# A change to a kernel

A Trainium2 kernel in Tile. Each change is traced through the code before it is run; then its result is given, and at the end why.

## The inputs

From the reference program:

~~~python
D_MODEL = 1024
BATCH = 1
SEQ = 1024
DEPTH = 2
DEC_BATCH = 1
DEC_SEQ = 32
PAST_LEN = 256
CHUNK = 64
N_MIXERS = 2
N_RET_LAYERS = (DEPTH + 1) // 2
N_GLA_LAYERS = DEPTH // 2
RET_HEADS = 4
RET_DK = D_MODEL // RET_HEADS
RET_DV = 2 * D_MODEL // RET_HEADS
RET_QK = RET_HEADS * RET_DK
RET_V = RET_HEADS * RET_DV
ROPE_BASE = 10000.0
GLA_HEADS = 4
GLA_DK = D_MODEL // 2 // GLA_HEADS
GLA_DV = D_MODEL // GLA_HEADS
GLA_QK = GLA_HEADS * GLA_DK
GLA_V = GLA_HEADS * GLA_DV
GLA_GATE_RANK = 16
GLA_TAU = 16.0
D_FF = 2816
CONV_W = 3
EPS = 1e-6
kernel_name = "hybrid_retention_gla_convffn_step"
_drawn_inputs = setup_inputs
def setup_inputs(seed: int = 0) -> dict:
    key = jax.random.key(seed)
    ks = jax.random.split(key, 24)
    nrm = lambda k, shape, s: jax.random.normal(k, shape, dtype=jnp.float32) * s
    D = D_MODEL
    return {
        "x_prompt": nrm(ks[0], (BATCH, SEQ, D), 1.0),
        "x_sample": nrm(ks[1], (DEC_BATCH, DEC_SEQ, D), 1.0),
        "state_ret": nrm(ks[2], (N_RET_LAYERS, DEC_BATCH, RET_HEADS, RET_DK, RET_DV), 0.5),
        "state_gla": nrm(ks[3], (N_GLA_LAYERS, DEC_BATCH, GLA_HEADS, GLA_DK, GLA_DV), 0.5),
        "cache_conv": nrm(ks[4], (DEPTH, DEC_BATCH, CONV_W - 1, 2 * D_FF), 1.0),
        "norm_mix": 1.0 + nrm(ks[5], (DEPTH, D), 0.02),
        "norm_ffn": 1.0 + nrm(ks[6], (DEPTH, D), 0.02),
        "norm_final": 1.0 + nrm(ks[7], (D,), 0.02),
        "ret_w_in": nrm(ks[8], (N_RET_LAYERS, D, 2 * RET_QK + 2 * RET_V), D ** -0.5),
        "ret_gn_g": 1.0 + nrm(ks[9], (N_RET_LAYERS, RET_HEADS, RET_DV), 0.02),
        "ret_w_out": nrm(ks[10], (N_RET_LAYERS, RET_V, D), RET_V ** -0.5),
        "gla_w_in": nrm(ks[11], (N_GLA_LAYERS, D, 2 * GLA_QK + 2 * GLA_V + GLA_GATE_RANK), D ** -0.5),
        "gla_w_a2": nrm(ks[12], (N_GLA_LAYERS, GLA_GATE_RANK, GLA_QK), GLA_GATE_RANK ** -0.5),
        "gla_b_a": nrm(ks[13], (N_GLA_LAYERS, GLA_QK), 0.01),
        "gla_norm_g": 1.0 + nrm(ks[14], (N_GLA_LAYERS, GLA_HEADS, GLA_DV), 0.02),
        "gla_w_out": nrm(ks[15], (N_GLA_LAYERS, GLA_V, D), GLA_V ** -0.5),
        "ffn_w_up": nrm(ks[16], (DEPTH, D, 2 * D_FF), D ** -0.5),
        "ffn_conv_w": nrm(ks[17], (DEPTH, CONV_W, 2 * D_FF), CONV_W ** -0.5),
        "ffn_conv_b": nrm(ks[18], (DEPTH, 2 * D_FF), 0.01),
        "ffn_w_down": nrm(ks[19], (DEPTH, D_FF, D), D_FF ** -0.5),
    }
def setup_inputs(seed=0):
    import zlib
    import numpy as np
    out = dict(_drawn_inputs(seed))
    spreads = {}
    factors = {'norm_final': 2.859,
     'ret_gn_g': 3.52,
     'gla_b_a': 8.0,
     'gla_norm_g': 6.459,
     'ffn_conv_b': 5.482}
    for name, (base, spread) in spreads.items():
        noise = np.random.default_rng([zlib.crc32(name.encode()), seed]).standard_normal(out[name].shape)
        drawn = base * np.exp(spread * noise) if base else spread * noise
        out[name] = __import__('jax').numpy.asarray(drawn.astype(out[name].dtype))
    for name, factor in factors.items():
        out[name] = (out[name] * factor).astype(out[name].dtype)
    return out
~~~

## The kernel

This version passes the check below. Parts that the changes do not touch are left out, as marked.

~~~python
from contextlib import ExitStack
import numpy as np
import concourse.bass as bass
import concourse.tile as tile
from concourse import mybir
from concourse._compat import with_exitstack
F32 = mybir.dt.float32
F32R = mybir.dt.float32r
U32 = mybir.dt.uint32
AF = mybir.ActivationFunctionType
ALU = mybir.AluOpType
PSUM = bass.MemoryType.PSUM
# ... lines 13 to 16 left out
TS = 32
T = TP + TS
PAST = 256
CH = [(0, 352), (352, 352), (704, 352)]
TH = 264
CQ = [(c * TH, TH) for c in range(4)]
CM = [(0, 384), (384, 384), (768, 288)]
RH, RDK, RDV = 4, 256, 512
GH, GDK, GDV = 4, 128, 256
NF = 22
# ... lines 27 to 32 left out
def minors(c):
    c0, n = CM[c]
# ... lines 35 to 42 left out
def trunk_kernel(ctx: ExitStack, tc: tile.TileContext, io):
    nc = tc.nc
    V, S, G, PE = nc.vector, nc.scalar, nc.gpsimd, nc.tensor
# ... lines 46 to 61 left out
    xh, xl = [XA[:, j * KT * T:(j + 1) * KT * T].rearrange("p (k t) -> p k t", k=KT) for j in range(2)]
    R = bp.tile([P, T], F32, tag="R", name="R")
    rc = bp.tile([P, 12], F32, tag="rc", name="rc")
    gcol = const("gcol", [P, 5, KT])
    ones = cp.tile([P, P], F32, tag="ones", name="ones")
    V.memset(ones, 1.0)
    epsc = cp.tile([P, 1], F32, tag="epsc", name="epsc")
    V.memset(epsc, EPS)
    cnt = [0]
    def uid():
        cnt[0] += 1
        return cnt[0]
    def raw_tile(name):
        return wp.tile([P, D], F32, tag="raw", name=name, bufs=3)
    def w_tile(name):
        return wp.tile([P, D], F32R, tag="w", name=name, bufs=10)
    def load_w(src, dst=None, after=None, queue=nc.sync, raw=None):
        i = uid()
        behind = None
        if raw is None:
            raw = raw_tile(f"raw{i}")
        else:
            raw, behind = raw
        load = queue.dma_start(raw, src)
        if behind is not None:
            order(load, behind)
        hi, lo = dst or (w_tile(f"whi{i}"), w_tile(f"wlo{i}"))
        ins = S.copy(hi, raw), V.tensor_tensor(lo, raw, hi.bitcast(F32), op=ALU.subtract)
        if after is not None:
            for a, b in zip(ins, after):
                if b is not None:
                    order(a, b)
        return hi, lo
    ahead, x_end, split_last, puts, turn_after = {}, [None], [None], [], []
    snap_after = [None]
    puts_after, wsl_last, behind, x_cast, split_cast = [None], [None], {}, [None], [None]
    def preload(*keys):
        for k in keys:
            ahead[k] = load_w(io[k[0]][k[1:]])
    def weights(*key, after=None):
        return ahead.pop(key) if key in ahead else load_w(io[key[0]][key[1:]], None, after)
    def proj(ps, w, c0, n):
        hi, lo = w
        for kt in range(KT):
            k = slice(kt * P, kt * P + P)
            rh = xh[:, kt, c0:c0 + n]
            PE.matmul(ps, hi[:, k], rh, start=kt == 0, stop=False)
            PE.matmul(ps, hi[:, k], xl[:, kt, c0:c0 + n], start=False, stop=False)
            mm = PE.matmul(ps, lo[:, k], rh, start=False, stop=kt == KT - 1)
        return mm
    sqb = [2]
    def sumsq(ss, kt, src, n, on_dve=False):
        def square(dst):
            if on_dve:
                V.tensor_tensor(dst, src, src, op=ALU.mult)
            else:
                S.activation(dst, src, AF.Square)
# ... lines 119 to 125 stand in the diff
            square(sq[:, :n])
            eng = V if kt % 2 == 0 else G
            eng.tensor_tensor(s_[:, :n], s_[:, :n], sq[:, :n], op=ALU.add)
    def split_x(idx, src, kt, c0, n):
        g = gcol[:, idx, kt:kt + 1]
        ins = S.activation(xh[:, kt, c0:c0 + n], src, AF.Copy, scale=g)
        V.scalar_tensor_tensor(xl[:, kt, c0:c0 + n], src, g, xh[:, kt, c0:c0 + n].bitcast(F32),
                               op0=ALU.mult, op1=ALU.subtract)
        return ins
    last_r = [None]
    def rsqrt(r_, t_, m_):
        if table[0] is None:
            S.activation(t_, m_, AF.Sqrt)
            V.reciprocal(r_, t_)
        else:
            order(S.activation(t_, m_, AF.Ln), table[0])
            last_r[0] = S.activation(r_, t_, AF.Exp, scale=-0.5)
            order(last_r[0], table[0])
        V.tensor_tensor(t_, r_, r_, op=ALU.mult)
        V.scalar_tensor_tensor(t_, t_, -0.5, m_, op0=ALU.mult, op1=ALU.mult)
        return V.scalar_tensor_tensor(r_, t_, 1.5, r_, op0=ALU.add, op1=ALU.mult)
    def rms_a(ss, c, ps, again=False, after=None):
        i = uid()
        if again and c == 2:
            for s_ in ss:
                G.tensor_copy(s_[:, 288:384].rearrange("p (j t) -> p j t", j=3),
                              s_[:, 256:288].unsqueeze(1).to_broadcast([P, 3, TS]))
        for m in range(3):
            for s_ in ss:
                mm = PE.matmul(ps[:, m:m + 1], s_[:, m * P:m * P + P], ones[:, 0:1],
                               start=s_ is ss[0], stop=s_ is ss[-1])
                if after is not None:
                    order(mm, after)
        tm = nps[0].tile([P, 2, 3], F32, tag="tm", name=f"tm{i}", bufs=2)
        m_, t_ = tm[:, 0], tm[:, 1]
        r_ = rc[:, 3 * c:3 * c + 3]
        V.tensor_scalar(m_, ps[:, 0:3], 1.0 / D, EPS, op0=ALU.mult, op1=ALU.add)
        rsqrt(r_, t_, m_)
        dg = nps[0].tile([P, 3, P], F32, tag="dg", name=f"dg{i}", bufs=1)
        V.tensor_tensor(dg, ident.unsqueeze(1).to_broadcast([P, 3, P]),
                        r_.unsqueeze(2).to_broadcast([P, 3, P]), op=ALU.mult)
        return dg
    def rms_b(dg, c, ps, copy=True):
        c0, n = CM[c]
        mm = PE.matmul(ps[:, :n], ones, dg.rearrange("p m t -> p (m t)")[:, :n], start=True, stop=True)
        if copy:
            S.copy(R[:, c0:c0 + n], ps[:, :n])
        return mm
    table, last_silu = [None], [None]
    def silu(a):
        last_silu[0] = S.activation(a, a, AF.Silu)
        return last_silu[0]
    def ln_exp_table(after):
        table[0] = S.preload_act_table_set("natural_log_exp_and_others")
        if after is not None:
            order(table[0], after)
    joined, row_end = [], []
    def rms_row(ss, c0, n, ps, after=None, join=False):
        i = uid()
        if join:
            joined[:] = [G.tensor_tensor(ss[0][:, :n], ss[0][:, :n], ss[1][:, :n], op=ALU.add)]
            ss = ss[:1]
        ps = ps[:, :n]
        for j, s_ in enumerate(ss):
            mm = PE.matmul(ps, ones, s_[:, :n], start=j == 0, stop=j == len(ss) - 1)
            if not join:
                joined[:] = [mm]
            if after is not None:
                order(mm, after)
        m_ = nps[0].tile([P, 384], F32, tag="dg", name=f"rm{i}", bufs=1)[:, :n]
        t_ = nps[0].tile([P, 384], F32, tag="sq", name=f"rt{i}", bufs=2)[:, :n]
        r_ = R[:, c0:c0 + n]
        if table[0] is None:
            ins = V.tensor_scalar(m_, ps, 1.0 / D, EPS, op0=ALU.mult, op1=ALU.add)
            rsqrt(r_, t_, m_)
            return ins
        order(S.activation(t_, ps, AF.Ln, scale=1.0 / D, bias=epsc), table[0])
        last_r[0] = S.activation(r_, t_, AF.Exp, scale=-0.5)
        order(last_r[0], table[0])
        squared = S.activation(t_, r_, AF.Square)
        order(squared, table[0])
        ins = V.tensor_scalar(m_, ps, 1.0 / D, EPS, op0=ALU.mult, op1=ALU.add)
        V.scalar_tensor_tensor(t_, t_, -0.5, m_, op0=ALU.mult, op1=ALU.mult)
        row_end[:] = [V.scalar_tensor_tensor(r_, t_, 1.5, r_, op0=ALU.add, op1=ALU.mult), squared]
        return ins
    def new_ss(depth=1):
        return [nps[0].tile([P, 384], F32, tag="ss", name=f"ss{uid()}", bufs=2 * depth) for _ in range(2)]
    def sample_x(pl):
        xs = pl.tile([P, KT, P], F32R, tag="xs", name=f"xs{uid()}")
        for j in range(4):
            S.copy(xs[:, :, j * TS:j * TS + TS], (xh if j < 3 else xl)[:, :, TP:T].bitcast(F32))
        return xs
    def value_rows(ps, w, t0, xs, x):
        for kt in range(KT):
# ... lines 220 to 226 left out
            if kt:
                PE.matmul(ps[:3 * TS], xs[:, kt, 0:3 * TS], lo, start=False, stop=False)
            PE.matmul(ps, xs[:, kt], hi, start=kt == 0, stop=kt == KT - 1)
            if kt == 0:
                PE.matmul(ps[:3 * TS], xs[:, kt, 0:3 * TS], lo, start=False, stop=False)
    def stack_left(dst, src, scale):
        a, b, c, d = [dst[j:j + TS] for j in range(0, P, TS)]
# ... lines 234 to 237 left out
    def stack_v(dst, ps, r_):
        l = slice(2 * TS, 3 * TS)
# ... lines 240 to 250 left out
    def x_sums(X, x1, x2, plain=True, spare=None):
        lo, hi = slice(0, 4), slice(4, 8)
        b11, b21, b12, b22 = x1[:, lo], x1[:, hi], x2 and x2[:, lo], x2 and x2[:, hi]
        def split(o, v):
            def run():
                x_cast[0] = S.copy(X[o][:, 0], v)
                return V.tensor_tensor(X[o][:, 1], v, X[o][:, 0].bitcast(F32), op=ALU.subtract)
# ... lines 258 to 269 left out
    def seven(X, wsrc, sm, snap_room, begin, put, first):
# ... lines 271 to 343 left out
        def product(f, s, i, after):
# ... lines 345 to 352 left out
            if bank not in d:
                d[bank] = sm("pu")
            ps = d[bank][:, :TH]
            wh, wl = W[f][m]
            x = X[s][m]
# ... lines 358 to 387 left out
    scr_x = io["scr_x"]
# ... lines 389 to 413 left out
    def retention():
        es = ExitStack()
        qkp = es.enter_context(pool("qkp"))
        XP = XA.rearrange("p (c f j k t) -> p c f j k t", c=4, f=2, j=2, k=4)
# ... lines 418 to 452 left out
        def value_weights(h, after=(None, None)):
# ... lines 454 to 458 left out
        for h in range(RH):
# ... lines 460 to 462 left out
            qs = rp.tile([P, 2, 2, TS], F32, tag="qs", name=f"qs{uid()}", bufs=2)
            def before(m):
                i = uid()
                t0 = m * P
                L = P if m < 8 else TS
# ... lines 468 to 533 left out
                if m == 2 and h == 0:
                    for j in range(4):
                        for f in range(2):
                            S.copy(xs[:, 4 * f:4 * f + 4, j * TS:j * TS + TS].rearrange("p k (c t) -> p k c t", c=4),
# ... lines 538 to 540 left out
            def output(ctx):
# ... lines 542 to 582 left out
                def norm(sm, after=None, i=i, on=on, L=L, t0=t0, h=h, sg=sg, kept=kept):
                    pt = sm(f"pt{i}").rearrange("p (e t) -> p e t", e=4)
# ... lines 585 to 647 left out
    def ret_in(XP, qk_tile, cs, decays):
# ... lines 649 to 655 left out
        def sm(name):
            return pp.tile([P, 512], F32, tag="ps", name=f"{name}{uid()}", bufs=8)
# ... lines 658 to 661 left out
        X = [{1: XP[:, 2 * s, 0], 2: XP[:, 2 * s, 1], 5: XP[:, 2 * s + 1, 0], 3: XP[:, 2 * s + 1, 1]}
             for s in range(2)]
        def more(s, tile_):
            X[s].update(zip((6, 7, 4), [tile_[:, o * 8 * TH:(o + 1) * 8 * TH].rearrange(
# ... lines 666 to 705 left out
        def row(c, xms, after, behind=None):
# ... lines 707 to 709 left out
            for j in range(n):
                src, L = (xm[c][:, j + 2 - n], P) if n == 2 or j else (xms[:TS], TS)
# ... lines 712 to 717 left out
            ps = sm("pn")
            for j, (o, k, L, i0) in enumerate(((0, at, P, 0), (P, at + 1, P, 0), (2 * P, 0, TS, 8 * c))):
# ... lines 720 to 726 left out
        def parts(c, after=None):
# ... lines 728 to 731 left out
        def plain(j, c, ds=(0, 1), after=None):
            for d in ds:
                ps = sm("pj")[:, :TH]
# ... lines 735 to 746 left out
                elif c == 3:
                    last.append(lambda j=j, d=d, ps=ps: S.copy(qk0[c][:, j, d], ps))
# ... lines 749 to 751 left out
        held, last = [], []
# ... lines 753 to 759 left out
        def sums(s):
            x1, x2 = xr[2 * s], xr[2 * s + 1]
            a, b = x_sums(X[s], x1, x2, False)
# ... lines 763 to 796 left out
        weight_sums, product, weight_steps = seven(X, wsrc, sm, lambda: room("sn"), begin, put, {})
        V.memset(rr, 1.0)
        xms = w_tile("xms").bitcast(F32)
        warm = sm("pw")
# ... lines 801 to 808 left out
        nc.sync.dma_start(xms[:TS], io["xM_s"])
# ... lines 810 to 818 left out
        plain(1, 0, after=mm)
# ... lines 820 to 825 left out
        before = end[0]
# ... lines 827 to 836 left out
        plain(1, 2, after=mm)
# ... lines 838 to 844 left out
        for f in last:
# ... lines 846 to 886 left out
    def gla(closers):
# ... lines 888 to 894 left out
        def groups_of(c):
            return [(0, 3, P)] if c < 2 else [(0, 2, P), (2, 3, TS)]
        def qk_products(h, c):
            c0, n = CM[c]
# ... lines 899 to 906 left out
        def qk_out(c, ps):
            c0, n = CM[c]
# ... lines 909 to 914 left out
        def gate(h, c):
            c0, n = CM[c]
# ... lines 917 to 922 left out
            t2 = t384(g1, "t2", bufs=1)
            V.tensor_scalar(t2[:, :n], pz[:, :n], ba[:, h:h + 1], 0.0, op0=ALU.add, op1=ALU.min)
            expln(t1[:, :n], t1[:, :n], AF.Exp, scale=-1.0)
            expln(t1[:, :n], t1[:, :n], AF.Ln, bias=1.0)
            V.tensor_tensor(t2[:, :n], t2[:, :n], t1[:, :n], op=ALU.subtract)
            b = t384(g1, "b")
            V.tensor_tensor_scan(b[:, :n], smask[:, :n], t2[:, :n], 0.0, op0=ALU.mult, op1=ALU.add)
            return b
        def project(h, c):
            if (h, c) == (0, 1):
                qk = qk_out(c, qk_products(h, c))
                return gate(h, c), *qk
            b = gate(h, c)
            return b, *qk_out(c, qk_products(h, c))
        def weigh(h, c, bqk):
            b, q, k = bqk
            c0, n = CM[c]
            X = {}
            for s in LEVELS:
                ncol = n if s <= 16 else n // 128 * 128
                bv = b[:, :ncol].rearrange("p (m s) -> p m s", s=2 * s)
                nblk = ncol // (2 * s)
                x = t384(g1, f"x{s}")
                dv = xv = x[:, :ncol].rearrange("p (m s) -> p m s", s=2 * s)
                G.tensor_tensor(dv, bv, bv[:, :, s - 1:s].to_broadcast([P, nblk, 2 * s]), op=ALU.subtract)
                expln(dv[:, :, :s], dv[:, :, :s], AF.Exp, scale=-1.0 / TAU)
                expln(dv[:, :, s:], dv[:, :, s:], AF.Exp, scale=1.0 / TAU)
                kq = k[:, :ncol].rearrange("p (m s) -> p m s", s=2 * s)
                qq = q[:, :ncol].rearrange("p (m s) -> p m s", s=2 * s)
                for ins in (V.tensor_tensor(xv[:, :, :s], dv[:, :, :s], kq[:, :, :s], op=ALU.mult),
                            V.tensor_tensor(xv[:, :, s:], dv[:, :, s:], qq[:, :, s:], op=ALU.mult)):
                    if masked[0] is not None:
                        order(ins, masked[0])
                    elif s <= 16:
                        order(ins, features[2])
                X[s] = x
            e = t384(g1, "e", bufs=1)
            expln(e[:, :n], b[:, :n], AF.Exp, scale=1.0 / TAU)
            ins = V.tensor_tensor(e[:, :n], e[:, :n], q[:, :n], op=ALU.mult)
            order(ins, features[2] if masked[0] is None else masked[0])
            qh = t384(g2, "qh", F32R, 2)
            ql = t384(g2, "ql", F32R, 2)
            S.copy(qh[:, :n], e[:, :n])
            ins = V.tensor_tensor(ql[:, :n], e[:, :n], qh[:, :n].bitcast(F32), op=ALU.subtract)
            if masked[0] is not None:
                order(ins, masked[0])
            eL = g2.tile([P, 3], F32, tag="eL", name=f"eL{uid()}", bufs=2)
            kd = t384(g1, "kd", bufs=1)
            for mi, (o, t0, L) in enumerate(minors(c)):
                G.tensor_tensor(kd[:, o:o + L], b[:, o:o + L],
                                b[:, o + L - 1:o + L].to_broadcast([P, L]), op=ALU.subtract)
                expln(eL[:, mi:mi + 1], b[:, o + L - 1:o + L], AF.Exp, scale=1.0 / TAU)
            expln(kd[:, :n], kd[:, :n], AF.Exp, scale=-1.0 / TAU)
            V.tensor_tensor(kd[:, :n], kd[:, :n], k[:, :n], op=ALU.mult)
            return q, k, X, qh, ql, kd, eL
        def scores(h, c, w):
            q, k, X, qh, ql, kd, eL = w
            mins = minors(c)
# ... lines 981 to 996 stand in the diff
                first_mask[0] = masked[0] = V.tensor_tensor(Av[:L, m0:m1, :L], pa[:L, m0:m1, :L],
                                            dmask[:L, :L].unsqueeze(1).to_broadcast([L, m1 - m0, L]), op=ALU.mult)
            for l0 in range(0, len(LOW), 2):
                pl = pp.tile([P, 2, 3, P // 2], F32, tag="lv", name=f"pl{uid()}", bufs=2)
# ... lines 1001 to 1010 stand in the diff
                        masked[0] = V.copy_predicated(
                            Av[:L, m0:m1, :L].rearrange("p m (b t) -> p m b t", t=2 * s)[:, :, :, s:],
                            lmask[:L, li, :L // 2].rearrange("p (b t) -> p b t", t=s).unsqueeze(1).to_broadcast(
                                [L, M, B, s]),
                            p_[:L, m0:m1, :L // 2].rearrange("p m (b t) -> p m b t", t=s))
            if c == 1:
                second_mask[0] = masked[0]
            pkt = pp.tile([P, 3, P], F32, tag="lv", name=f"pkt{uid()}", bufs=2)
            for mi, (o, t0, L) in enumerate(mins):
                PE.transpose(pkt[:L, mi], kd[:, o:o + L], ident)
            Ahv, Alv, khv, klv = [t384(g2, t, F32R, 2).rearrange("p (m i) -> p m i", i=P)
                                  for t in ("Ah", "Al", "kh", "kl")]
            for m0, m1, L in groups:
                if L == TS:
                    stack_left(Ahv[:, m0, :L], Av[:L, m0, :L], 1.0)
                    stack_left(khv[:, m0], pkt[:L, m0], 1.0)
                    continue
                S.copy(Ahv[:L, m0:m1, :L], Av[:L, m0:m1, :L])
                V.tensor_tensor(Alv[:L, m0:m1, :L], Av[:L, m0:m1, :L], Ahv[:L, m0:m1, :L].bitcast(F32),
                                op=ALU.subtract)
                S.copy(khv[:L, m0:m1], pkt[:L, m0:m1])
                V.tensor_tensor(klv[:L, m0:m1], pkt[:L, m0:m1], khv[:L, m0:m1].bitcast(F32),
                                op=ALU.subtract)
            return Ahv, Alv, qh, ql, khv, klv, eL
        wv = {}
        state = {}
        def mix(h, c, u, late):
            Ah, Al, qh, ql, kh, kl, eL = u
            c0, n = CM[c]
            mins = minors(c)
            groups = groups_of(c)
            if c == 0:
                wv[h] = [load_w(io["w_gv"][h, t], None, (None, second_mask[0])) for t in range(2)]
                if h == GH - 1:
                    preload(("w_gg", 0), ("w_gg", 1))
                state[h] = None
            if (h, c) == units[-1]:
                oraw = w_tile(f"oraw{uid()}").bitcast(F32)[:, :3 * GDV].rearrange(
                    "p (m e) -> p m e", m=3)
            else:
                oraw = g2.tile([P, 3, GDV], F32, tag="oraw", name=f"oraw{uid()}", bufs=2)
            ss = g2.tile([P, 3, 4], F32, tag="gss", name=f"gss{uid()}", bufs=2)
            vs = {}
            def split_state(st, tag):
                sh = g2.tile([P, GDV], F32R, tag=f"gSh{tag}", name=f"gSh{uid()}", bufs=1 if tag else 2)
                sl = g2.tile([P, GDV], F32R, tag=f"gSl{tag}", name=f"gSl{uid()}", bufs=1)
                S.copy(sh, st)
                V.tensor_tensor(sl, st, sh.bitcast(F32), op=ALU.subtract)
                return sh, sl
            if c == 2:
                st = g2.tile([P, GDV], F32, tag="gSi", name=f"gS{uid()}")
                nc.sync.dma_start(st, io["state_gla"][h])
                s_in = st, *split_state(st, "i")
            def value(mi):
                o, t0, L = mins[mi]
                m = t0 // P
                pv = pp.tile([P, GDV], F32, tag="v", name=f"pv{uid()}", bufs=2)
                def wpart(kt):
# ... lines 1069 to 1072 left out
                if t0 >= TP:
                    stack_v(vh, pv, rc[:, 8:9])
                    vs[mi] = vh, None
# ... lines 1076 to 1080 left out
                vs[mi] = vh, vl
            def attend(mi):
                o, t0, L = mins[mi]
                vh, vl = vs[mi]
# ... lines 1085 to 1090 left out
                if samp:
                    PE.matmul(pu, kh[:, mi], vh, start=True, stop=True)
                else:
                    PE.matmul(pu, kh[:, mi], vh, start=True, stop=False)
                    PE.matmul(pu, kl[:, mi], vh, start=False, stop=False)
                    PE.matmul(pu, kh[:, mi], vl, start=False, stop=True)
                sn = g2.tile([P, GDV], F32, tag="gS", name=f"gS{uid()}", bufs=2)
                if cross:
                    V.scalar_tensor_tensor(sn, st, eL[:, mi:mi + 1], pu, op0=ALU.mult, op1=ALU.add)
# ... lines 1100 to 1106 left out
                if samp:
                    PE.matmul(po[:L], Ah[:, mi, :L], vh, start=True, stop=False)
                else:
                    PE.matmul(po, Ah[:, mi], vh, start=True, stop=False)
                    PE.matmul(po, Al[:, mi], vh, start=False, stop=False)
                    PE.matmul(po, Ah[:, mi], vl, start=False, stop=not cross)
# ... lines 1113 to 1116 left out
                S.activation(oraw[:L, mi], po[:L], AF.Square, accum_out=ss[:L, mi, 0:1])
                S.copy(oraw[:L, mi], po[:L])
# ... lines 1119 to 1126 left out
            def scaled():
                for m0, m1, L in groups:
# ... lines 1129 to 1139 left out
                    for mi in range(m0, m1):
                        V.tensor_scalar(oraw[:L, mi], oraw[:L, mi], ss[:L, mi, 2:3], None, op0=ALU.mult)
            def store(lv, room):
                for e in range(2):
                    pt = lv("pt")[:, :3 * P].rearrange("p (m i) -> p m i", m=3)
                    for mi, (o, t0, L) in enumerate(mins):
                        PE.transpose(pt[:, mi, :L], oraw[:L, mi, e * P:e * P + P], ident[:L, :L])
# ... lines 1147 to 1155 left out
        def gates_in(c):
            c0, n = CM[c]
            ps = pp.tile([P, 512], F32, tag="pj", name=f"pa{c0}", bufs=2)
# ... lines 1159 to 1197 left out
        tails.append(lambda sm: store[1](sm, lambda: w_tile(f"ot{uid()}").bitcast(F32)))
        es.close()
    scr_h = io["scr_h"]
    tails = []
    def run_tails(sm):
        while tails:
            tails.pop()(sm)
# ... lines 1205 to 1207 left out
    class Down:
        def __init__(self, nk, wsrc, hsrc, chunks, res, sm, keep, hold):
            self.nk, self.wsrc, self.hsrc, self.chunks, self.res, self.sm = nk, wsrc, hsrc, chunks, res, sm
# ... lines 1211 to 1216 left out
        def early(self, kt, after=None):
# ... lines 1218 to 1269 left out
        def run(self, room, evict, norm_a, norm_b, done, nxt=(), nxt_sums=lambda: None, pre=None):
            self.room = room
            nk, sm, keep = self.nk, self.sm, self.keep
            todo, ss, last = [], None, None
# ... lines 1274 to 1277 left out
            for c, (c0, n) in enumerate(self.chunks):
# ... lines 1279 to 1292 left out
                def mm(i, nt):
                    if nt not in ps:
                        ps[nt] = sm("pd")
# ... lines 1296 to 1301 left out
                for i, kt in enumerate(kts):
# ... lines 1303 to 1309 left out
                    if c == 0 and i == 3:
                        run_tails(sm)
# ... lines 1312 to 1319 left out
                    if c == 0 and i < 2 and self.banks:
                        if i == 0:
                            left = sm("pt")
                            ps.update({nt: sm("pd") for nt in range(KT - 1)})
# ... lines 1324 to 1349 left out
                    if i < J:
                        for nt in range(KT - 1):
                            mm(i, nt)
                        if i == J - 1:
                            dg[0] = self.rm = norm_a(c - 1, prev)
                            if pre is not None:
                                pre(last)
                    else:
# ... lines 1358 to 1366 left out
                        todo.extend(done(c - 1, last))
                last = xr
            return ss, todo, xr
    def ffn_up(l, X, fc, sm):
        cw, cc, cst, room = fc
        U, last_put = {}, [None]
        def put(f, j, s, half, op, t, b):
            u = U[f][:, j]
            t0 = (2 * s + half) * TH
            parts = [(2 + t0, 0, TH)] if t0 + TH <= TP else [(2 + t0, 0, TP - t0), (TP + 4, TP - t0, TS)]
# ... lines 1377 to 1383 left out
        def edges(f):
            u = U[f]
            ins = [G.memset(u[:, :, 0:2], 0.0)]
            ins += [G.tensor_copy(u[:, j, TP + 2:TP + 4], cc[:, j * NF + f]) for j in range(2)]
# ... lines 1388 to 1390 left out
        weight_sums, product, weight_steps = seven(X, lambda f: (io["w_up"][l, f], io["w_up"][l, NF + f]), sm,
                                     lambda: room("sn"), begin, put, FIRST)
        def conv(f):
            u, c = U.pop(f), room("c").rearrange("p (j t) -> p j t", j=2)
            for j in range(2):
                nt = j * NF + f
# ... lines 1397 to 1405 left out
            nc.sync.dma_start(scr_h[f, :, 0:TP], c[:, 0, 0:TP])
            nc.sync.dma_start(scr_h[f, :, TP:T], c[:, 0, TP + 2:T + 2])
        seq = [(k + 0.35 * (k == 10), 0, k) for k in range(7 * NF)]
        seq += [(k + 7.1 if k < 2 else 9.9 + 0.1 * k if k < 7 else max(k + 3.5, 7.3 + 0.6 * k), 1, k)
                for k in range(7 * NF)]
        at = {(0, 1, 6): (0, 1, 5), (1, 0, 3): (0, 1, 4), (1, 0, 4): (0, 1, 6), (1, 0, 5): (0, 1, 6), (2, 0, 0): (1, 0, 4)}
        def go(todo, early, after):
            ends = {}
            for n, (_, s, k) in enumerate(sorted(seq)):
                f, i = divmod(k, 7)
                if s == 0 and i == 2 + (f == 1) and 0 < f < NF - 1:
                    weight_sums(f + 1, (lo, row_end[1], lo) if f == 1 else None)
                if s == 0 and f == NF - 1 and i in (3, 6):
# ... lines 1419 to 1439 left out
                    order(split_cast[0], hi)
                    edges(1)
                if s == 1 and i == 6:
                    conv(f)
            nc.sync.dma_start(io["o_conv"][l], cst)
        return lambda: weight_sums(0), go
    def rooms(**rings):
        at = dict.fromkeys(rings, 0)
        def room(name):
            home, offs, size = rings[name]
            o = offs[at[name] % len(offs)]
            at[name] += 1
            return home[:, o:o + size]
        return room
    def ring(o, size, bufs, home):
        return home, [o + i * size for i in range(bufs)], size
    def second(l, scr, wg, wo, gncol, ntile, nxt):
        last = l == 1
        idx = 2 * l + 1
        es, en = ExitStack(), ExitStack()
        nps[0] = en.enter_context(pool(f"n{l}", side="right"))
        fp = es.enter_context(pool(f"f{l}", side="right"))
        pp = es.enter_context(pool(f"pps{l}", space=PSUM))
        def sm(name):
            return pp.tile([P, 512], F32, tag="ps", name=f"{name}{uid()}", bufs=8)
        cw = fp.tile([P, NUP, 4], F32, tag="cw", name=f"cw{l}")
        nc.sync.dma_start(cw, io["convp"][l])
        cc = fp.tile([P, NUP, 2], F32, tag="cc", name=f"cc{l}")
        nc.sync.dma_start(cc, io["cache"][l])
        cst = fp.tile([P, NUP, 4], F32, tag="cst", name=f"cst{l}")
        HR = fp.tile([P, 6 * TH], F32, tag="hr", name=f"HR{l}")
        ear = ExitStack()
        AR = ear.enter_context(pool(f"ar{l}", side="right")).tile([P, 16 * TH + 4 * (T + 4)], F32, tag="AR", name=f"AR{l}")
        ex = ExitStack()
        XH = ex.enter_context(pool(f"xh{l}")).tile([P, 16 * TH], F32R, tag="XH", name=f"XH{l}")
        XB = ex.enter_context(pool(f"xb{l}")).tile([P, 32 * TH], F32R, tag="XB", name=f"XB{l}")
        if wg:
            gn = fp.tile([P, ntile], F32, tag="gn", name=f"gn{l}")
            nc.sync.dma_start(gn, gncol)
            gt = rooms(o=ring(0, T, 3, AR), sg=ring(3 * T, T, 3, AR), t=(XB, [8 * TH + 4 * D, 0], 6 * TH))
            hg = [XH[:, q * 8 * TH:(q + 1) * 8 * TH].rearrange("p (k j t) -> p k j t", k=4, j=2) for q in range(2)]
            d1s[l].groups.update({(0, q): h for q, h in enumerate(hg)})
            for f in range(ntile):
                w = weights(wg, f)
                o, sg = gt("o"), gt("sg")
                nc.sync.dma_start(o, scr[f])
                for c, (c0, n) in enumerate(CH):
                    ps = sm("pg")
                    proj(ps[:, :n], w, c0, n)
                    V.tensor_tensor(sg[:, c0:c0 + n], ps[:, :n], R[:, c0:c0 + n], op=ALU.mult)
                run_tails(sm)
                silu(sg)
                V.scalar_tensor_tensor(sg, o, gn[:, f:f + 1], sg, op0=ALU.mult, op1=ALU.mult)
                t = gt("t").rearrange("p (c j t) -> p c j t", c=3, j=2)
                sv = sg.rearrange("p (c t) -> p c t", c=4)
                for h, l_, v in ((hg[f // 4][:, f % 4, 0], hg[f // 4][:, f % 4, 1], sv[:, 0]),
                                 (t[:, :, 0], t[:, :, 1], sv[:, 1:])):
                    S.copy(h, v)
# ... lines 1498 to 1504 stand in the diff
                         hq=ring(0, 8 * TH, 2, XH))
            def droom(name):
                v = rest(name)
                return (v[:, :D], v[:, D:]) if name == "kw" else v
            def evict(c, nt, a, ps, ss):
                ins = V.tensor_tensor(a, a, ps, op=ALU.add)
                sumsq(ss, nt, a, TH)
                c0, n = CQ[c]
                if nt % 2:
                    def store(x=d1.xr, behind=d1.asked):
                        order(G.dma_start(scr_x[:, nt - 1:nt + 1, c0:c0 + n], x[:, nt - 1:nt + 1]), behind)
                    if nt < KT - 1:
                        store()
                    else:
                        stores.append(store)
                return ins
            def norm(c, ss, after=None):
                ins = rms_row(ss, *CQ[c], sm("pn"), after, c < 3)
                stores.pop()(behind=joined[0])
                return ins
            first, stores = [], []
            def pre(xr, dst=None):
                for kt in range(KT):
                    ins = S.activation((xr if dst is None else dst)[:, kt], xr[:, kt], AF.Copy,
                                       scale=gcol[:, idx, kt:kt + 1])
                    if dst is None:
                        order(ins, last_r[0])
            def done(c, xr, spare=None):
                c0, n = CQ[c]
                def scale(k):
                    def run(behind=None):
                        a = xr[:, k:k + 4]
                        ins = V.tensor_tensor(a, a, R[:, c0:c0 + n].unsqueeze(1).to_broadcast([P, 4, n]), op=ALU.mult)
                        if behind is not None:
                            order(ins, behind)
                    return run
                if c % 2 == 0:
                    first.append(xr)
                    a, b = x_sums(X[c // 2], xr, None)
                    return [scale(0), a, scale(4), b]
                a, b = x_sums(X[c // 2], first[-1], xr, True, spare)
                return [scale(0)] + a + [scale(4)] + b
            d1 = d1s[l]
            d1.sm = sm
            if l == 0:
                d1.homes = {k: (XA[:, o * 8 * TH:], 1) for k, o in ((3, 2), (8, 3), (9, 4), (10, 5), (11, 6))}
                d1.homes.update({2: (XA[:, 7 * 8 * TH:], 2), 4: (XB, 2)})
                d1.spare = HR
            uroom = rooms(u=(AR, [16 * TH, 16 * TH + 2 * (T + 4)], 2 * (T + 4)), sn=ring(0, TH, 6, HR),
                          c=ring(0, 2 * (T + 2), 1, AR))
            sums, go = ffn_up(l, X, (cw, cc, cst, uroom), sm)
            ss, todo, xr = d1.run(droom, evict, norm, None, done, (), sums, pre)
            later(todo, len(todo))
            o = 16 * TH + 2 * (T + 4)
            gx = AR[:, o:o + 8 * TH].rearrange("p (k t) -> p k t", k=KT)
            go([lambda after: (norm(3, ss, after), pre(xr, gx))] + done(3, gx, xr[:, 0:4]), down.early, d1.last_mm)
        def second_room(dp):
            rest = rooms(xr=ring(0, KT * 384, 2, AR), hr=ring(0, 384, 4, HR), sq=ring(KT * 768, 384, 6, AR))
            def room(name):
                if name == "kw":
                    v = dp.tile([P, 2, D], F32R, tag="kw", name=f"kw{uid()}", bufs=3)
                    return v[:, 0], v[:, 1]
                if name in ("hh", "hl"):
                    return dp.tile([P, 384], F32R, tag=name, name=f"{name}{uid()}", bufs=6)
                return rest(name)
            return room
        if last:
            ln_exp_table(last_silu[0])
            with pool("db") as dp:
                final_phase(down, second_room(dp), sm)
            ear.close()
            es.close()
            en.close()
            return
        ln_exp_table(last_silu[0])
        gc = ExitStack()
        gla_constants(gc.enter_context(pool("gc")))
        held = []
        with pool("db") as dp:
            def evict(c, nt, a, ps, ss):
                c0, n = CM[c]
                V.tensor_tensor(a, a, ps, op=ALU.add)
                def rest():
                    split_x(2, a, nt, c0, n)
                    sumsq(ss, nt, a, n)
                    nc.sync.dma_start(scr_x[:, nt, c0:c0 + n], a)
                held.append(rest)
                while held and (c < 2 or nt == KT - 1):
                    held.pop(0)()
            ss, todo, xr = down.run(second_room(dp), evict,
                                    lambda c, ss: rms_a(ss, c, sm("pn")), lambda c, dg: rms_b(dg, c, sm("pr")),
                                    lambda c, xr: [], nxt)
        def tail(sm):
            rms_b(rms_a(ss, 2, sm("pn"), True), 2, sm("pr"))
        tails.append(tail)
        ear.close()
        es.close()
        gla([en.close])
        gc.close()
    def final_phase(down, room, sm):
        def scale_g(a, nt):
            return S.activation(a, a, AF.Copy, scale=gcol[:, 4, nt:nt + 1])
        squares = []
        def evict(c, nt, a, ps, ss):
            V.tensor_tensor(a, a, ps, op=ALU.add)
            n = a.shape[1]
            if c < 2:
                sumsq(ss, nt, a, n)
                scale_g(a, nt)
                return
            sq = (ss[nt] if nt < 2 else room("sq"))[:, :n]
            squares.append(sq)
            S.activation(sq, a, AF.Square)
            if 0 < nt < KT - 2:
                V.tensor_tensor(squares[0], squares[0], sq, op=ALU.add)
# ... lines 1620 to 1628 stand in the diff
        def done(c, xr):
            return [lambda kt=kt: scale(c, xr, kt) for kt in range(0, KT, 2)]
        down.by_tile = 3
        ss, todo, xr = down.run(room, evict, norm, None, done)
        norm(2, squares[0:1] + squares[6:])
        for nt in range(KT - 2, KT):
            order(scale_g(xr[:, nt], nt), row_end[1])
        for kt, m in ((0, 2), (2, 2), (4, 2), (6, 1), (7, 1)):
            scale(2, xr, kt, m)
    d1s = [Down(16, lambda k: io["w_ro"][k], None, CQ, io["xT"], None, range(5, 8), 4),
           Down(8, lambda k: io["w_go"][k], None, CQ, scr_x, None, range(0, 3), 3)]
    d1s[0].gsrc = lambda c, q: io["scr_hr"][c, q]
    d1s[1].gsrc = lambda c, q: io["scr_hg"][c - 1, q]
    d1s[0].kts = {c: [5, 6, 7, 4, 2, 3, 0, 1] + list(range(8, 16)) for c in range(1, 4)}
    d1s[1].stay, d1s[1].kts = True, {3: [3, 0, 1, 4, 5, 6, 7, 2]}
    d1s[0].banks = (0, 1, 2, 3), (4, 5, 6, 7)
    retention()
    second(0, None, None, "w_ro", None, 16, [("w_gqk", 0, 0), ("w_gqk", 0, 1)])
    second(1, scr_og, "w_gg", "w_go", io["ggn"], 8, [])
def _quarters(a):
    n, m = TP // 4, TS // 4
    return np.concatenate([a[..., s] for c in range(4)
                           for s in (slice(c * n, c * n + n), slice(TP + c * m, TP + c * m + m))], -1)
def _constants():
    f = np.float32
    e = (-np.arange(128, dtype=f) / f(128.0)).astype(np.float64)
    inv = np.power(10000.0, e).astype(f)
    pos = np.concatenate([np.arange(TP), PAST + np.arange(TS)]).astype(f)
    ang = (inv[:, None] * pos[None, :]).astype(f).astype(np.float64)
    c = {"cos": _quarters(np.cos(ang).astype(f)), "sin": _quarters(np.sin(ang).astype(f))}
    i = np.arange(P)
    rmask = np.zeros((P, RH, P), np.float64)
    rcol = np.zeros((P, RH, 4), np.float64)
    for h in range(RH):
        g = GAMMA[h]
        rmask[:, h, :] = np.where(i[:, None] <= i[None, :], RDK ** -0.5 * g ** (-(i[:, None] + 1.0)), 0.0)
        rcol[:, h, 0] = g ** (127.0 - i) * RDK ** -0.5
        rcol[:, h, 1] = np.where(i < TS, g ** np.maximum(31.0 - i, 0.0), 0.0) * RDK ** -0.5
        rcol[:, h, 2] = g ** (i + 1.0)
        rcol[:, h, 3] = g ** (2.0 * (i + 1.0))
    c["rmask"] = rmask.astype(f)
    c["rcol"] = rcol.astype(f)
    c["ident"] = np.eye(P, dtype=f)
    j, q = i[:, None], i[None, :]
    def level(s):
        return (j // (2 * s) == q // (2 * s)) & (j % (2 * s) < s) & (q % (2 * s) >= s)
    c["dmask"] = ((j == q) | level(64) | level(32) | level(16)).astype(f)
    c["lmask"] = np.stack([level(s)[:, i % (2 * s) >= s] for s in LOW], 1).astype(np.uint32)
    sm = np.ones((P, 384), f)
    sm[:, ::P] = 0.0
    c["smask"] = sm
    return c
def _layout(inp):
    a = {k: np.asarray(v) for k, v in inp.items()}
    asc = np.ascontiguousarray
    def ktiles(w):
        n = w.shape[1] // P
# ... lines 1686 to 1718 left out
    d["w_down"] = asc(a["ffn_w_down"].reshape(2, NF, P, D))
# ... lines 1720 to 1732 left out
_SCRATCH = {"scr_hg": (3, 2, P, 4, 2, TH), "scr_x5": (2, P, 2, 4, TH), "scr_q": (RH - 1, 4, P, 2, 2, TH), "scr_sg": (16, P, T),
            "scr_hr": (4, RH, P, 4, 2, TH), "scr_og": (8, P, T), "scr_h": (NF, P, T), "scr_x": (P, KT, T)}
def kernel(**inputs):
# ... lines 1736 to 1739 left out
    io = {}
    for name, a in arrays.items():
        io[name] = nc.dram_tensor(name, a.shape, mybir.dt.from_np(a.dtype), kind="ExternalInput").ap()
    for name, shape in _OUTS.items():
        io[name] = nc.dram_tensor(name, shape, F32, kind="ExternalOutput").ap()
    for name, shape in _SCRATCH.items():
        io[name] = nc.dram_tensor(name, shape, F32, kind="Internal").ap()
# ... lines 1747 to 1761 left out
~~~

## The check

Each version is built for the chip and then run in the instruction-level simulator with its race detector on. The run must end, and the outputs must be finite and agree with the reference within bounds. A version can fail by a data race, a semaphore race, a deadlock, NaN or inf, wrong values, a read of memory that it has not written, or a refusal by the build. The simulator fills memory that was never written with NaN and refuses most reads of bytes that still belong to an earlier tile. Tile gives a tile its slot at its first write; tiles of one tag take their slots in the order in which the code first writes them, while other ready work may be reordered; a deadlock over slots is found when the kernel is built.

## Change 1, to the kernel above

~~~diff
--- before.py
+++ after.py
@@ -119,7 +119,7 @@
         s_ = ss[kt % len(ss)]
         if kt < len(ss):
             square(s_[:, :n])
-            if n < 384:
+            if n == CM[2][1]:
                 G.memset(s_[:, n:], 1.0)
         else:
             sq = nps[0].tile([P, 384], F32, tag="sq", name=f"sq{uid()}", bufs=sqb[0])
@@ -981,16 +981,13 @@
             groups = groups_of(c)
             pa = pp.tile([P, 3, P], F32, tag="lv", name=f"pa{uid()}", bufs=2)
             for mi, (o, t0, L) in enumerate(mins):
-                for a in range(0, L, TS):
-                    PE.matmul(pa[a:a + TS, mi, :L], k[:, o + a:o + a + TS], q[:, o:o + L], start=True, stop=True)
+                PE.matmul(pa[:L, mi, :L], k[:, o:o + L], q[:, o:o + L], start=True, stop=True)
                 for s in (64, 32, 16):
                     for a in range(0, L, 2 * s):
                         if a + 2 * s > L:
                             continue
-                        for b in range(a, a + s, TS):
-                            e = min(b + TS, a + s)
-                            PE.matmul(pa[b:e, mi, a + s:a + 2 * s], X[s][:, o + b:o + e],
-                                      X[s][:, o + a + s:o + a + 2 * s], start=True, stop=True)
+                        PE.matmul(pa[a:a + s, mi, a + s:a + 2 * s], X[s][:, o + a:o + a + s],
+                                  X[s][:, o + a + s:o + a + 2 * s], start=True, stop=True)
             A = t384(g1, "A", bufs=1)
             Av = A.rearrange("p (m i) -> p m i", i=P)
             for m0, m1, L in groups:
@@ -1001,10 +998,9 @@
                 two = [(li, LOW[li], pl[:, li - l0]) for li in (l0, l0 + 1)]
                 for li, s, p_ in two:
                     for mi, (o, t0, L) in enumerate(mins):
-                        for a in range(0, L, TS):
-                            PE.matmul(p_[a:a + TS, mi, :L // 2], X[s][:, o + a:o + a + TS],
-                                      X[s][:, o:o + L].rearrange("p (b t) -> p b t", t=2 * s)[:, :, s:],
-                                      start=True, stop=True)
+                        PE.matmul(p_[:L, mi, :L // 2], X[s][:, o:o + L],
+                                  X[s][:, o:o + L].rearrange("p (b t) -> p b t", t=2 * s)[:, :, s:],
+                                  start=True, stop=True)
                 for li, s, p_ in two:
                     for m0, m1, L in groups:
                         M, B = m1 - m0, L // (2 * s)
@@ -1498,7 +1494,8 @@
                     V.tensor_tensor(l_, v, h.bitcast(F32), op=ALU.subtract)
                 nc.sync.dma_start(io["scr_hg"][:, f // 4, :, f % 4].rearrange("c p j t -> p c j t"), t.bitcast(F32))
             ln_exp_table(last_silu[0])
-        down = Down(NF, lambda k: io["w_down"][l, k], lambda k: scr_h[k], CM, scr_x, sm, range(6, 9), 3)
+        down = Down(NF, lambda k: io["w_down"][l, k], lambda k: scr_h[k], CH if last else CM, scr_x, sm,
+                    range(6, 9), 3)
         with ex:
             X = x_room([(XB, 0), (XB, 1), (XB, 2), (XB, 3), (XH, 0), (XH, 1)])
             rest = rooms(xr=(AR, [16 * TH, 24 * TH, 8 * TH, 0], 8 * TH), kw=ring(8 * TH, 2 * D, 3, XB),
@@ -1620,9 +1617,9 @@
             if nt < KT - 2:
                 scale_g(a, nt)
         def norm(c, ss):
-            rms_row(ss, *CM[c], sm("pn"), None, c < 2)
+            rms_row(ss, *CH[c], sm("pn"), None, c < 2)
         def scale(c, xr, kt, m=2):
-            c0, n = CM[c]
+            c0, n = CH[c]
             a = xr[:, kt:kt + m]
             V.tensor_tensor(a, a, R[:, c0:c0 + n].unsqueeze(1).to_broadcast([P, m, n]), op=ALU.mult)
             (S if c == 2 and kt % 4 else nc.sync).dma_start(io["o_y"][:, kt:kt + m, c0:c0 + n], a)
~~~

### Trace

1. The hunks in order.
 - `sumsq`: the `G.memset(s_[:, n:], 1.0)` now runs only for n == `CM[2][1]` = 288. It touches tag "ss" tiles, [P, 384].
 - `scores`, first part: the k·q product goes from 32-row strips to one matmul per minor; the levels 64, 32 and 16 lose their inner 32-row split. It touches `pa`, tag "lv", PSUM.
 - `scores`, second part: the low-level products into `p_` (a view of `pl`, tag "lv") become one matmul per minor and level.
 - `second`: the final `Down` of layer 1 takes `CH` (three chunks of 352) in place of `CM` (384, 384, 288).
 - `final_phase`: `norm` and `scale` use `CH`. This touches `R`, `io["o_y"]` and the rooms "xr", "hr" and "sq".

2. The memset. Which widths reach `sumsq` in the printed lines? The `d1` evict gives TH = 264, layer 0's second evict gives 384, 384, 288, and the final phase now gives 352 for c = 0 and 1. The widths that lose the fill are 264 and 352, so columns 264:384 or 352:384 of an "ss" tile stay unwritten. Is any of this read? The `d1` norm is `rms_row(ss, *CQ[c], ...)`. It reads `ss[0][:, :n]`, `ss[1][:, :n]` in the join and `s_[:, :n]` in the matmul, with n = 264. The final norm reads `[:, :352]`. The accumulating branch also slices `[:, :n]`. No read passes the written width.

3. The reader of all 384 columns is `rms_a`, through `s_[:, m * P:m * P + P]` for m = 0..2. It is called from layer 0's run with `CM` chunks and from `tail` with c = 2. For c = 0 and 1 all 384 columns are squared. For c = 2, n = 288 still equals `CM[2][1]`, so 288:384 is filled with 1.0 before the matmul of m = 2 covers 256:384. Layer 0 has `last` false, so `CH if last else CM` keeps its widths. The `tail` call rewrites 288:384 from 256:288 first. That reader is covered.

4. The diagonal product. For L = 128 the old trips were a = 0, 32, 64, 96, each writing rows a..a+31 over all columns :128 from `k[:, o + a:o + a + TS]`. The new one writes rows 0..127 from `k[:, o:o + L]`: the same elements. The stationary operand is 128×128, the moving one 128 wide, and the contraction GDK = 128 partitions. For L = 32 (the sample minor, c = 2) old and new are the same instruction.

5. The levels. s = 64: a = 0, rows 0:64, columns 64:128; the old code did b = 0 and b = 32 separately. s = 32: a = 0 and 64, 32 rows each, one trip before too. s = 16: a = 0, 32, 64, 96, rows a:a+16; the old b = a, e = a + 16 was identical. Output starts are 0, 32, 64 or 96, the column positions the Trainium skill page on TensorE gives. For L = 32, s = 64 and 32 skip by `a + 2 * s > L`, and s = 16 runs on `X[16]`, which is built to `ncol = n`. No row shifts.

6. Do the larger matmuls break written-bits? The tile is 3·128·4 = 1536 bytes, in one 2 KiB bank. Every matmul has `start=True, stop=True`. The Trainium skill's PSUM page says a first matmul clears bits, not data, over the bank in the written quadrants, and overwrites its own elements. Nothing in `pa` or `pl` accumulates, so a wider clear loses no sum. The overwrite of the level blocks must follow the diagonal product: the TensorE page says matmuls start and complete in program order, so PSUM writes land in issue order. Could Tile reorder them? They overlap in `pa`, a write after a write that Tile tracks. All use the full row group (K = 128), so no two row tiles collide in a bank.

7. The low levels. `p_[:L, mi, :L // 2]` takes `X[s][:, o:o + L]`, with the same moving view as before: 128 by 64, or 32 by 16 for the sample. `pl` is 2·3·64·4 = 1536 bytes. The later `copy_predicated` reads rows :L and :L // 2 columns, all written. Its read from VectorE waits on the matmuls by tile dependency. Tag and order of first writes do not change.

8. The final chunks. `CH` is (0, 352), (352, 352), (704, 352): it ends at 1056 = T, without gaps. Room sizes: "xr" is 8·384 per slot and needs 8·352; "hr", "hh", "hl" and "sq" are 384 wide; the kw tiles do not depend on n. AR has 16·264 + 4·1060 = 8464 columns when T + 4 = 1060: 4224 + 4240 = 8464. The rings end at 6144 + 6·384 = 8448, unchanged. PSUM takes 352 fp32 = 1408 bytes in a bank.

9. Does any width mismatch remain between `Down` and `final_phase`? `Down` is given its chunks and loops `enumerate(self.chunks)`. Evict takes `n = a.shape[1]`, which is 352. `norm` writes `R[:, c0:c0 + n]` and `scale` reads the same span, both from `CH`; `o_y` is stored to those columns. No `CM` stays in `final_phase`. For c = 2 `sq` is `[:, :n]`, and the last norm sums `squares[0:1] + squares[6:]` over 352 columns. The column map agrees.

10. Are `scr_x` and `scr_h` ready? Chunk 0 reads columns 0..351, quarters 0 and 1; chunk 1 reads 352..703, quarters 1 and 2; chunk 2 reads 704..1055, quarters 2 and 3. The old chunks 0..383, 384..767 and 768..1055 met the same quarter stores. `scr_h` is stored as 0:TP and TP:T; only chunk 2 meets the second store, as with 768.. before. The sets of producers per chunk are equal.

11. Do hidden parts of `Down` assume 384? `early` and most of `run` are left out. The class already serves 264, 384 and 288 with rooms wider than n (288 in a slot of 384), and reads its width from the chunk tuple in the printed loop. No printed line ties a buffer to 384 exactly.

12. Weighing: no fault follows from printed lines. The riskiest access is a read of "ss" past n after the fill is narrowed; `s_[:, :n]` in `rms_row` closes it, with the 288 case kept for `rms_a`. Next is the 352 chunk inside the unseen body of `Down`. The forecast is a pass.

Verdict before the run: it passes the check (chance of passing: 88 in 100).

### Result

The version passed the check. It also gave the right result on a Trainium2 chip.

## Why change 1 passed

A near version read memory that it had not written, or went out of bounds:

~~~text
RuntimeError: Attempt to read data for psum tensor pl1085_17558 (id: 531) accessed memory that's potentially conflicting with
  - pr1061_17339 (line 1153, id: 524)
~~~

From that version to this one (the hunks that bear on the fault; 4 others are left out):

~~~diff
--- before.py
+++ after.py
@@ -1002,9 +999,7 @@
                 for li, s, p_ in two:
                     for mi, (o, t0, L) in enumerate(mins):
-                        for a in range(0, L, TS):
-                            h = a // 2
-                            PE.matmul(p_[a:a + TS, mi, h:h + TS // 2], X[s][:, o + a:o + a + TS],
-                                      X[s][:, o + a:o + a + TS].rearrange("p (b t) -> p b t", t=2 * s)[:, :, s:],
-                                      start=True, stop=True)
+                        PE.matmul(p_[:L, mi, :L // 2], X[s][:, o:o + L],
+                                  X[s][:, o:o + L].rearrange("p (b t) -> p b t", t=2 * s)[:, :, s:],
+                                  start=True, stop=True)
                 for li, s, p_ in two:
                     for m0, m1, L in groups:
~~~

The change could most easily have broken at the low-level products into `pl`. The reader, `copy_predicated`, takes `p_[:L, m0:m1, :L // 2]` whole: 128 rows by 64 columns for a full minor, 32 by 16 for the sample. The mask `lmask` selects which elements are stored, but the operand still covers all of them. The line `PE.matmul(p_[:L, mi, :L // 2], X[s][:, o:o + L], ...)` writes exactly that rectangle for every `mi`. The kernel before the change wrote the same rectangle in strips `p_[a:a + TS, mi, :L // 2]`, whose columns were already complete.

The near version wrote only `p_[a:a + TS, mi, h:h + TS // 2]` with `h = a // 2`: four 32 by 16 blocks, 2048 of 8192 elements of a full minor. The rest kept what an earlier PSUM tile left. The message names it: the read of `pl1085_17558` conflicts with `pr1061_17339`, a "pr" tile. The deciding rule comes from the message: the read of a predicated copy may not cover bytes that still belong to an earlier tile, whatever the predicate. Whether the near version gives right values on a chip is not run.

The narrowed memset holds because `rms_row` reads only `[:, :n]`, and `rms_a`, which reads all 384 columns, meets only n = 384 or the filled 288.

The trace in hindsight. The forecast was right. Step 7 decided it: it matched the rows and columns that `copy_predicated` reads with those the new matmul writes. Steps 2 and 3 close the memset by bounding what `sumsq`, `rms_row` and `rms_a` read of the "ss" tiles; the add into `squares[0]` in `final_phase`, which they do not name, is cut to `[:, :n]` as well. The recounts agree: 1536 bytes for `pa` and `pl`, 8464 columns for AR, rings ending at 8448, and equal quarter sets for the old and new chunks. One size in step 7 is wrong: for the sample the moving view is 128 partitions by 16 columns, and 32 by 16 is the rectangle written. Step 11 rested on left-out lines of `Down`; the pass settles that doubt about 352-wide chunks there.

To carry over. When matmuls into a PSUM tile are split or merged, compare the union of written rows and columns with the full operand of each reader, counting elements that a predicated copy masks off as read.
